# A change to a kernel

A Trainium2 kernel in raw Bass. Each change is traced through the code before it is run; then its result is given, and at the end why.

## The inputs

From the reference program:

~~~python
D_MODEL = 2048
BATCH = 1
SEQ = 256
DEPTH = 2
DEC_BATCH = 1
DEC_SEQ = 32
PAST_LEN = 512
CHUNK = 64
Q_BLOCK = 128
HEAD_DIM = 128
N_HEADS = D_MODEL // HEAD_DIM
H_A = N_HEADS // 2
KV_A = max(H_A // 4, 1)
H_B = N_HEADS - H_A
H_C = N_HEADS // 2
H_D = N_HEADS - H_C
IDX_HEADS = 8
IDX_DIM = 64
TOPK_MAX = 256
T5_BUCKETS = 32
T5_MAX_DIST = 128
D_LEFT_CHUNKS = 8
D_BAND_LEFT = D_LEFT_CHUNKS * CHUNK
D_REL_CLIP = 128
D_FF = 4 * D_MODEL
MIX_WIDTH = N_HEADS * HEAD_DIM
EVEN_SIZES = (H_A * HEAD_DIM, KV_A * HEAD_DIM, KV_A * HEAD_DIM, IDX_HEADS * IDX_DIM, IDX_DIM, IDX_HEADS,
              H_B * HEAD_DIM, H_B * HEAD_DIM, H_B * HEAD_DIM, H_B)
ODD_SIZES = (H_C * HEAD_DIM, H_C * HEAD_DIM, H_C * HEAD_DIM, H_D * HEAD_DIM, H_D * HEAD_DIM, H_D * HEAD_DIM)
EVEN_WIDTH = sum(EVEN_SIZES)
ODD_WIDTH = sum(ODD_SIZES)
N_EVEN = (DEPTH + 1) // 2
N_ODD = DEPTH // 2
EPS = 1e-6
NEG_INF = -1e30
F32 = jnp.float32
kernel_name = "hybrid_streaming_encoder_step"
~~~

The reference program's inputs, by name, type and shape:

~~~text
x_prompt: float32 [1, 256, 2048]
x_sample: float32 [1, 32, 2048]
cache_a_k: float32 [1, 1, 512, 2, 128]
cache_a_v: float32 [1, 1, 512, 2, 128]
cache_a_kidx: float32 [1, 1, 512, 64]
cache_b_k: float32 [1, 1, 512, 8, 128]
cache_b_v: float32 [1, 1, 512, 8, 128]
cache_b_logf: float32 [1, 1, 512, 8]
cache_c_k: float32 [1, 1, 512, 8, 128]
cache_c_v: float32 [1, 1, 512, 8, 128]
cache_d_k: float32 [1, 1, 512, 8, 128]
cache_d_v: float32 [1, 1, 512, 8, 128]
attn_norm: float32 [2, 2048]
mlp_norm: float32 [2, 2048]
w_in_even: float32 [1, 2048, 5200]
w_out_even: float32 [1, 2048, 2048]
w_in_odd: float32 [1, 2048, 6144]
w_out_odd: float32 [1, 2048, 2048]
a_q_norm: float32 [1, 128]
a_k_norm: float32 [1, 128]
b_q_norm: float32 [1, 128]
b_k_norm: float32 [1, 128]
forget_bias: float32 [1, 8]
t5_bias: float32 [32, 8]
d_q_norm: float32 [1, 128]
d_k_norm: float32 [1, 128]
d_rel_bias: float32 [1, 257, 8]
w_up: float32 [2, 2048, 8192]
w_down: float32 [2, 8192, 2048]
~~~

## The kernel

This version passes the check below. Parts that the changes do not touch are left out, as marked.

~~~python
from contextlib import ExitStack
import numpy as np
import concourse.bass as bass
from concourse import mybir
ALU = mybir.AluOpType
ACT = mybir.ActivationFunctionType
AX = mybir.AxisListType
F32 = mybir.dt.float32
F32R = mybir.dt.float32r
P = 128
D = 2048
KT = D // P
TP, TS = 256, 32
T = TP + TS
L = 512 + TS
PAST = 512
# ... lines 17 to 20 left out
IDX_H, IDX_D = 8, 64
SMALL = IDX_D + IDX_H + H
# ... lines 23 to 67 left out
QUADS = [(ph, g) for ph, n in (("A", 3), ("B", 4), ("D", 4)) for g in range(n)]
WINDOWS = {ph: s[-1] + {"A": 3, "B": 4, "C": 5, "D": 4}[ph] for ph, s in START.items()}
IN_WINDOWS, OUT_WINDOWS = IN_B * CH, OUT_G * HALF_CH
W_DOTS_S, W_FOLD, W_DOTS, W_V_A, W_PICK, W_LF = 2, 4, 4, 16, 12, 13
# ... lines 72 to 78 left out
WIDE = TP + P
# ... lines 80 to 93 left out
def build(nc, ins, outs):
    with ExitStack() as ctx:
# ... lines 96 to 98 left out
        def sem(name):
            if name not in sems:
                sems[name] = ctx.enter_context(nc.semaphore(name))
            return sems[name]
# ... lines 103 to 116 left out
        proj = sb("proj", [P, 24, T])
        acc = sb("acc", [P, 4 * T])
        tmp = sb("tmp", [P, 4 * T])
        scr = sb("scr", [P, 10320])
        rinv = sb("rinv", [P, T])
        ident = sb("ident", [P, P])
        ones = sb("ones", [P, P])
        upto = sb("upto", [P, P])
        fold = sb("fold", [P, TS])
        rep = sb("rep", [TS, P])
# ... lines 127 to 147 left out
        ps = ctx.enter_context(nc.psum_tensor("ps", [P, 8, 512], F32))
        flat = ps[:, :, :].rearrange("p b n -> p (b n)")
# ... lines 150 to 154 left out
        def q_tiles(ph, h, n=1):
            at = h if ph in "AC" else 16 + h
            return proj[:, at:at + n, :]
        def k_tile(ph, h):
            return proj[:, 8 + h, :] if ph in "AC" else k_bd[:, h, :]
        def pair_squares(ph, i):
            return sqs_dq[i % 2] if ph in "BD" and i >= 4 else sqs[i % 2]
        def v_tile(ph, h):
            return proj[:, 10 + h, :] if ph == "A" else proj[:, 16 + h, :] if ph == "C" else v_bd[:, h, :]
        def norm_pair(ph, i):
            if ph == "A":
                return proj[:, 2 * i:2 * i + 2, :]
            return k_bd[:, 2 * i:2 * i + 2, :] if i < 4 else proj[:, 8 + 2 * i:10 + 2 * i, :]
        def s3(at, a, b):
            return scr[:, at:at + a * b].rearrange("p (a b) -> p a b", a=a)
        pt = [scr[:, 640 * i:640 * i + 640] for i in range(2)]
        sqs = [acc[:, 2 * T * i:2 * T * (i + 1)].rearrange("p (f t) -> p f t", f=2) for i in range(2)]
        spread_rows = tmp[:, 0:4 * T].rearrange("p (f t) -> p f t", f=4)
        def spread_pair(ph, i):
            return spread_quad(ph, i // 2)[:, 2 * (i % 2):2 * (i % 2) + 2, :]
        def spread_quad(ph, g):
            return spread_rows if ph == "A" or g < 2 else proj[:, 12:16, :] if g == 2 else proj[:, 8:12, :]
        def spread_count(ph, g):
            return 16 * (QUADS.index((ph, g)) + 1)
        sqs_dq = [scr[:, 2 * T * i:2 * T * (i + 1)].rearrange("p (f t) -> p f t", f=2) for i in range(2)]
        squares_dim = [v_bd[:, 0:2, :], v_bd[:, 2:4, :]]
        probs = [tmp[:, 544 * i:544 * i + 544] for i in range(2)]
        addend = [acc[:, 544 * i:544 * i + 544] for i in range(2)]
        v_new, k_past, v_past = {}, {}, {}
        for ph in PH:
            n = PH[ph]["nkv"]
            m = 2 if ph == "A" else 4
            at, k_at, v_at = {"A": (1280, 2048, 3072), "B": (4096, 1280, 7168), "C": (1280, 4352, 6400),
                              "D": (4096, 1280, 7168)}[ph]
            v_new[ph] = scr[:, at:at + 3 * n * HD].rearrange("p (b h d) -> p b h d", b=3, h=n)
# ... lines 190 to 196 stand in the diff
        sel, sel_s = s3(8896, 2, TP), scr[:, 9408:9408 + L]
        later_m, mask_c, mask_cn = scr[:, 8448:8576], scr[:, 8576:8960], scr[:, 8960:8992]
        xs = [acc[:, 0:640], scr[:, 0:640]]
        ys = [tmp[:, 0:640], scr[:, 640:1280]]
        zs = [scr[:, 8992:9632], scr[:, 9632:10272]]
        small = proj[0:SMALL, 16, :]
        def rows_out(ph, n):
            return (xs if ph == "C" else probs)[n % 2][:, 0:HD]
        def mixed_at(ph, n):
            return ps[:, 7, P:2 * P] if n >= H and ph != "A" else ps[:, 7, 0:P]
        mean_sq, correction = scr[:, 0:T], scr[:, T:2 * T]
        block = ctx.enter_context(nc.Block())
        landed = [sem(f"raw_landed{i}") for i in range(CH)]
        x_landed = [sem(f"x_landed{i}") for i in range(CH)]
        START_ORDER = ((0, 0, 2), (1, 2, 6), (2, 6, 8), (3, 8, 8))
        POOL_PAIRS = 5
        high_ready, low_ready, chunk_used = sem("high_ready"), sem("low_ready"), sem("chunk_used")
        evacuated = sem("banks_evacuated")
        squared, hid_high_ready, hid_low_ready = sem("squared"), sem("hid_high_ready"), sem("hid_low_ready")
        x_high_ready, x_low_ready = sem("x_high_ready"), sem("x_low_ready")
        sum_ready, ss_ready, ln_done, rinv_ready = sem("sum_ready"), sem("ss_ready"), sem("ln_done"), sem("rinv_ready")
        mean_ready = sem("mean_ready")
        low_sums, summed = sem("low_sums"), sem("summed")
        consts = sem("consts")
# ... lines 221 to 225 left out
        def _(sp):
            w = ins["w"]
            for kk in range(CH):
                sp.dma_start(raw[:, kk, :], w[kk, :, :]).then_inc(landed[kk], 16)
                sp.dma_start(resid[:, CK * kk:CK * kk + CK, :], ins["x"][:, CK * kk:CK * kk + CK, :])\
# ... lines 231 to 237 left out
        def _(pe):
# ... lines 239 to 268 left out
            def group(n, odd, moving, tiles=GF, rows=P, ready=None, apart=False, lead=0, window=None):
                if not isinstance(n, int) or n >= 2:
                    pe.wait_ge(evacuated, n - 1 + lead)
                for kk in range(CH):
# ... lines 273 to 275 left out
                    for k2 in range(CK):
                        k = kk * CK + k2
                        high, low = moving(k)
                        for f in range(tiles):
                            at = (k2 * GF + f) * P
                            out = ps[0:rows, 2 * odd + f, 0:T]
                            wh = w_high[:, kk % 2, at:at + rows]
                            end = k == KT - 1
                            out_low = ps[0:rows, 4 + 2 * odd + f, 0:T] if apart else out
                            pe.matmul(out, wh, high, start=k == 0, stop=end and apart)
                            pe.matmul(out_low, wh, low, start=k == 0 and apart, stop=False)
                            last = pe.matmul(out_low, w_low[:, kk % 2, at:at + rows], high,
# ... lines 288 to 333 left out
            def norm_sums(ph, g):
# ... lines 335 to 337 left out
                elif ph == "A":
                    pe.wait_ge(sem("A_score_copied"), 1)
# ... lines 340 to 344 left out
                for j in range(heads_of(ph, g)):
                    last = pe.matmul(ps[TS * j:TS * j + TS, b, 0:T], ones[:, 0:TS],
                                     pair_squares(ph, 2 * g + j // 2)[:, j % 2, :], start=True, stop=True)
                last.then_inc(sem(ph + "_sums"), 1)
            def turn_v(ph, h):
# ... lines 350 to 365 left out
                pe.transpose(ps[:, b, 0:128], v[:, 0:128], ident[:, :])
                pe.transpose(ps[:, b, 128:256], v[:, 128:256], ident[:, :])
                pe.transpose(ps[0:TS, b, 256:384], v[:, 256:288], ident[:, :]).then_inc(sem(ph + "_v_turned"), 1)
# ... lines 369 to 376 left out
            def scores(ph, n):
# ... lines 378 to 385 left out
                if n < H:
# ... lines 387 to 390 left out
                    for (at, keys), queries in zip(HALVES, (q[:, P:TP], q[:, 0:P])):
                        last = pe.matmul(ps[:, b, at:at + keys], queries, k[:, 0:keys], start=True, stop=True)
                else:
# ... lines 394 to 400 left out
                    for j in range(4):
# ... lines 402 to 404 left out
                        pe.matmul(flat[32 * j:32 * j + 32, 2048:2048 + PAST], q, kp, start=True, stop=True)
                        last = pe.matmul(flat[32 * j:32 * j + 32, 2048 + PAST:2048 + L], q, k_tile(ph, kn)[:, TP:T],
                                         start=True, stop=True)
                last.then_inc(sem(ph + "_scored"), 1)
            def turn(ph, n):
# ... lines 410 to 413 left out
                if n < H:
                    pe.transpose(ps[:, 6, 0:128], p[:, 256:384], ident[:, :])
                    pe.transpose(ps[:, 6, 128:256], p[:, 0:128], ident[:, :])
                    pe.transpose(ps[:, 6, 256:384], p[:, 128:256], ident[:, :]).then_inc(sem(ph + "_turned"), 1)
                else:
                    for b in range(4):
                        pe.transpose(ps[:, 6, b * P:b * P + P], p[:, b * P:b * P + P], ident[:, :])
                    pe.transpose(ps[0:TS, 5, 384:512], p[:, PAST:L], ident[:, :]).then_inc(sem(ph + "_turned"), 1)
            def values(ph, n):
# ... lines 423 to 436 left out
                else:
                    u = n - H
                    pe.wait_ge(sem(ph + "_v_past"), 16 * (u + 1) if ph != "A" else 16)
                    if ph == "A":
# ... lines 441 to 443 left out
                        last = pe.matmul(ps[:, 7, 0:P], v_new[ph][0:TS, 2, u, :], w[0:TS, PAST:PAST + P],
                                         start=False, stop=True)
                    else:
                        for b in range(4):
                            for j in range(4):
                                at = b * P + TS * j
                                pe.matmul(ps[TS * j:TS * j + TS, 7, 0:HD], w[:, at:at + TS], v_past[ph][:, b, j, :],
                                          start=b == 0, stop=False)
                        for j in range(4):
                            at = PAST + TS * j
                            last = pe.matmul(ps[TS * j:TS * j + TS, 7, 0:HD], w[0:TS, at:at + TS],
                                             v_new[ph][0:TS, 2, 4 * u + j, :], start=False, stop=True)
                last.then_inc(sem(ph + "_mixed"), 1)
            def turn_mixed(ph, n):
                pe.wait_ge(sem(ph + "_rows_copied"), n - H + 1)
                pe.transpose(mixed_at(ph, n), rows_out(ph, n), ident[:, :]).then_inc(sem(ph + "_rows_turned"), 1)
            def attend(ph, w):
                for n in jobs_at(ph, w, 3):
                    if n >= H and ph in "BD":
                        turn_mixed(ph, n)
                for n in jobs_at(ph, w, 3, 2):
                    values(ph, n)
                for n in jobs_at(ph, w, 2, 1):
                    turn(ph, n)
                for n in jobs_at(ph, w):
                    scores(ph, n)
            def turn_iw():
                pe.wait_ge(evacuated, G_SMALL + 1)
                pe.transpose(ps[:, 6, 0:SMALL], small[:, 0:P], ident[0:SMALL, 0:SMALL])
                pe.transpose(ps[:, 6, SMALL:2 * SMALL], small[:, P:TP], ident[0:SMALL, 0:SMALL])
# ... lines 474 to 507 stand in the diff
                pe.wait_ge(sem("A_pt_copied"), H)
                pe.wait_ge(hid_low_ready, hid_at["A"] + H)
                pe.wait_ge(sem("B_v_copied"), H)
                pe.matmul(flat[:, 3072:3072 + PAST], rep[:, :], score_s[:, 0:PAST], start=True, stop=True)
                pe.matmul(flat[:, 3072 + PAST:3072 + L], rep[:, :], score_s[:, PAST:L], start=True, stop=True)\
                  .then_inc(sem("A_spread"), 1)
            def window_a(w):
                attend("A", w)
                prelude("A", w)
# ... lines 517 to 526 stand in the diff
                    forget()
                if w == W_SPREAD:
                    spread()
            def window_b(w):
                prelude("B", w)
                attend("B", w)
            def window_c(w):
                prelude("C", w)
                for n in jobs_at("C", w, 4):
                    if n >= H:
                        turn_mixed("C", n)
                for n in jobs_at("C", w, 3):
                    values("C", n)
                for n in jobs_at("C", w, 2):
                    if n < H:
                        later(n)
                    else:
                        turn_weights(n)
                for n in jobs_at("C", w):
                    sticks(n)
                early("D", w)
            def window_d(w):
                prelude("D", w)
                attend("D", w)
            def forget():
                pe.wait_ge(sem("B_lf"), 1)
                pe.wait_ge(sem("A_relu"), 10)
# ... lines 554 to 560 left out
                for j in range(4):
                    out = ps[32 * j:32 * j + 32, 4, 2 * H:2 * H + 2]
                    for b in range(4):
                        pe.matmul(out, ones[:, 0:TS], lf_past[:, b, j:j + 5:4], start=b == 0, stop=False)
                    pe.matmul(out, upto[0:TS, 0:TS], lf[0:TS, 2, j:j + 5:4], start=False, stop=True)
# ... lines 566 to 574 left out
                out = ps[0:H, 7, 0:TS]
                for a in range(4):
                    pe.matmul(out, lf_past[:, a, :], ones[:, 0:TS], start=a == 0, stop=False)
                pe.matmul(out, lf[0:TS, 2, :], upto[0:TS, 0:TS], start=False, stop=True).then_inc(sem("B_cum"), 1)
            def sticks(n):
                if n == 0:
                    pe.wait_ge(sem("C_v_copied"), H)
                if n < H:
# ... lines 583 to 585 left out
                    q, k = proj[:, n, :], proj[:, 8 + n, :]
                    pe.matmul(ps[:, b, 0:TP], k[:, 0:P], q[:, 0:TP], start=True, stop=True)
                    last = pe.matmul(ps[:, b, TP:TP + P], k[:, P:TP], q[:, P:TP], start=True, stop=True)
                else:
# ... lines 590 to 595 left out
                    for j in range(4):
                        h = 4 * u + j
                        q = proj[:, h, TP:T]
                        pe.matmul(flat[32 * j:32 * j + 32, 2048:2048 + PAST], q, k_past["C"][:, j, :], start=True, stop=True)
                        last = pe.matmul(flat[32 * j:32 * j + 32, 2048 + PAST:2048 + L], q, proj[:, 8 + h, TP:T],
# ... lines 601 to 613 left out
            def turn_weights(n):
# ... lines 615 to 619 left out
                for b in range(4):
                    pe.transpose(ps[:, 6, b * P:b * P + P], x[:, b * P:b * P + P], ident[:, :])
                pe.transpose(ps[0:TS, 5, 384:512], x[:, PAST:L], ident[:, :]).then_inc(sem("C_turned"), 1)
            pe.wait_ge(const_set, 1)
            pairs(G_INA, IN_A, X, x_tiles(0), apart=True, window=sum_after(0, 3))
            group(G_SMALL, G_SMALL % 2, X, tiles=1, rows=SMALL, apart=True)
# ... lines 626 to 636 left out
        def _(act):
            act.dma_start(gains[:, :, :], ins["gains"]).then_inc(sem("gains_landed"), 16)
# ... lines 639 to 698 left out
            def rsqrt(ph, g):
                at, rows = QUADS.index((ph, g)), TS * heads_of(ph, g)
# ... lines 701 to 704 left out
                act.activation(rs[0:rows, :], ps[0:rows, b, 0:T], ACT.Ln, bias=eps[0:rows, :], scale=1.0 / HD)\
                   .then_inc(sem(ph + "_ln"), 1)
                act.wait_ge(sem(ph + "_ln"), g + 1)
                act.activation(rs[0:rows, :], rs[0:rows, :], ACT.Exp, scale=-0.5).then_inc(sem("norm_rooted"), 1)
                act.wait_ge(sem("norm_rooted"), at + 1)
                act.dma_start(norm_rows[at, 0:rows // TS, :], rs[0:rows:TS, :]).then_inc(sem("norm_stored"), 16)
# ... lines 711 to 717 left out
            def copy_v(ph, h):
# ... lines 719 to 721 left out
                act.activation(v_new[ph][0:TS, 2, h, :], ps[0:TS, b, 256:384], ACT.Copy)\
# ... lines 723 to 745 left out
            def pt_copy(ph, n):
# ... lines 747 to 752 left out
                else:
                    act.activation(w[:, 0:512], ps[:, 6, 0:512], ACT.Copy)
                    act.activation(w[0:TS, 512:640], ps[0:TS, 5, 384:512], ACT.Copy).then_inc(sem(ph + "_pt_copied"), 1)
# ... lines 756 to 766 left out
                    f = f0 + 4 * (n - H)
                    act.activation(hid(True, f, 4)[:, :, TP:T], mixed_at(ph, n).rearrange("p (j t) -> p j t", j=4),
                                   ACT.Copy).then_inc(hid_high_ready, 1)
            def copy_rows(ph, n):
                act.wait_ge(sem(ph + "_mixed"), n + 1)
                if ph == "C":
                    act.activation(rows_out(ph, n), ps[:, 7, 0:HD], ACT.Copy).then_inc(sem(ph + "_rows_copied"), 1)
                else:
                    act.wait_ge(sem(ph + "_inv"), n - H + 1)
                    act.activation(rows_out(ph, n), ps[:, 7, 0:HD], ACT.Copy, scale=inv[:, n % 2, 0:1])\
                       .then_inc(sem(ph + "_rows_copied"), 1)
            def attend(ph, w):
                for n in jobs_at(ph, w, 3):
                    if n >= H and ph in "BD":
                        mixed_high(ph, n)
                for n in jobs_at(ph, w, 2, 1):
                    pt_copy(ph, n)
                for n in jobs_at(ph, w, 3, 2):
                    if n >= H and ph in "BD":
                        copy_rows(ph, n)
                    else:
                        mixed_high(ph, n)
            def dots_relu(x):
                act.wait_ge(sem("A_dots"), 3 + x)
                if x >= 2:
# ... lines 792 to 801 stand in the diff
                act.wait_ge(sem("B_lf_act"), 1)
                act.activation(lf_t[:, :, :], lf_t[:, :, :], ACT.Exp, scale=-1.0).then_inc(sem("B_lf_act"), 1)
                act.wait_ge(sem("B_lf_act"), 2)
                act.activation(lf_t[:, :, :], lf_t[:, :, :], ACT.Ln, bias=one[:, :]).then_inc(sem("B_lf_act"), 1)
            def before(ph):
                def run(w):
                    for n in jobs_at(ph, w, 1):
                        exps(ph, n)
                return run
            def window_a(w):
                prelude("A", w)
                if W_DOTS <= w < W_DOTS + 8:
                    dots_relu(w - W_DOTS)
                if W_DOTS_S <= w < W_DOTS_S + 2:
                    sample_relu(w - W_DOTS_S)
                if w == W_LF - 1:
                    forget()
                attend("A", w)
                early("B", w)
            def window_b(w):
                prelude("B", w)
                attend("B", w)
            def window_d(w):
                prelude("D", w)
                attend("D", w)
            def softplus_part(n):
# ... lines 828 to 833 left out
                act.activation(x, flat[:, at:at + w], ACT.Abs).then_inc(sem("C_act"), 1)
# ... lines 835 to 846 left out
            def copy_weights(n):
                act.wait_ge(sem("C_turned"), n - H + 1)
                y = ys[n % 2]
                act.activation(y[:, 0:PAST], ps[:, 6, 0:PAST], ACT.Copy)
                act.activation(y[0:TS, PAST:640], ps[0:TS, 5, 384:512], ACT.Copy).then_inc(sem("C_pt_copied"), 1)
# ... lines 852 to 870 left out
            act.dma_start(ident[:, :], ins["c_ident"]).then_inc(consts, 16)
            act.dma_start(upto[:, :], ins["c_upto"]).then_inc(consts, 16)
            act.dma_start(fold[:, :], ins["c_fold"]).then_inc(consts, 16)
            act.dma_start(rep[:, :], ins["c_rep"]).then_inc(consts, 16)
            act.dma_start(qk_gain[:, :], ins["qk_gain"]).then_inc(consts, 16)
            act.dma_start(fbias[:, :], ins["fbias"]).then_inc(consts, 16)
            act.dma_start(lf_past[:, :, :], ins["lf_past"]).then_inc(sem("B_lf_past"), 16)
            def low_copy(n, odd, tiles=GF, rows=P):
# ... lines 879 to 881 left out
                act.copy(tmp2[0:rows, 0:tiles, :], ps[0:rows, 4 + 2 * odd:4 + 2 * odd + tiles, 0:T]).then_inc(low_sums, 1)
# ... lines 883 to 893 left out
            low_copy(G_SMALL, G_SMALL % 2, 1, SMALL)
# ... lines 895 to 918 left out
        def _(dve):
            chain = [0]
            def link(ins_):
                chain[0] += 1
                ins_.then_inc(sem("dve_chain"), 1)
                dve.wait_ge(sem("dve_chain"), chain[0])
# ... lines 925 to 939 left out
            def evac_in(n, odd, at, i_norm=None):
                before(n, i_norm=i_norm)
                if at < H:
                    dve.scalar_tensor_tensor(proj[:, at:at + 2, :], ps[:, 2 * odd:2 * odd + 2, 0:T], SCALE, rb,
                                             ALU.mult, ALU.mult).then_inc(evacuated, 1)
                else:
                    dve.tensor_tensor(proj[:, at:at + 2, :], ps[:, 2 * odd:2 * odd + 2, 0:T], rb, ALU.mult)\
                       .then_inc(evacuated, 1)
                low(n + 1, 1)
            def evac_apart(n, odd, out, rows=P, first=False):
# ... lines 950 to 958 left out
                both = tmp2[0:rows, 0:tiles, :]
                dve.wait_ge(low_sums, n + 1)
                dve.tensor_tensor(both, ps[0:rows, 2 * odd:2 * odd + tiles, 0:T], both, ALU.add).then_inc(summed, 1)
                dve.wait_ge(summed, n + 1)
                dve.tensor_tensor(out, both, rinv[0:rows, :].unsqueeze(1).to_broadcast([rows, tiles, T]), ALU.mult)\
# ... lines 964 to 992 left out
            def norm(i):
# ... lines 994 to 997 left out
                link(dve.tensor_tensor(correction, rinv[:, :], rinv[:, :], ALU.mult))
                link(dve.scalar_tensor_tensor(correction, correction, -0.5, mean_sq, ALU.mult, ALU.mult))
                link(dve.scalar_tensor_tensor(rinv[:, :], correction, 1.5, rinv[:, :], ALU.add, ALU.mult))
# ... lines 1001 to 1006 left out
            def phase_beside(base, prev, window, windows):
                first, second = window
                for w in range(max(IN_WINDOWS, windows)):
                    first(w)
                    if w < IN_WINDOWS:
                        g, c = w // CH, base * CH + w + 2
                        if w % CH == CH - 1:
                            if g == 8:
                                dve.wait_ge(sem(prev + "_stored"), stored_at[prev])
                                if prev == "A":
                                    dve.wait_ge(sem("A_ik_moved"), 64)
                            dve.wait_ge(chunk_used, (base + g + 1) * CH)
                            out = v_bd[:, 2 * g:2 * g + 2, :] if g < 4 else k_bd[:, 2 * g - 8:2 * g - 6, :] if g < 8 \
                                else proj[:, 2 * g:2 * g + 2, :]
# ... lines 1021 to 1056 left out
            def logits(ph, n):
# ... lines 1058 to 1065 left out
                if ph == "B":
                    dve.wait_ge(sem("B_addend"), n + 1)
                    if n < H:
                        for i, (at, keys) in enumerate(HALVES):
                            last = dve.scalar_tensor_tensor(
                                p[:, at:at + keys], ps[:, 4 + n % 2, at:at + keys], cum_q[:, 1 - i, n:n + 1],
                                addend[n % 2][:, at:at + keys], ALU.add, ALU.add)
                    else:
                        last = dve.scalar_tensor_tensor(p[:, 0:L], flat[:, 2048:2048 + L],
                                                        cum_qs[:, n - H:n - H + 1], addend[n % 2][:, 0:L],
                                                        ALU.add, ALU.add)
                else:
# ... lines 1078 to 1083 left out
                    else:
                        last = dve.tensor_tensor(p[:, 0:L], flat[:, 2048:2048 + L], addend[n % 2][:, 0:L], ALU.add)
                last.then_inc(sem(ph + "_s_read"), 1)
                dve.wait_ge(sem(ph + "_s_read"), n + 1)
                if n < H:
                    for i, (at, keys) in enumerate(HALVES):
                        last = dve.tensor_reduce(nmax[:, r, i:i + 1], p[:, at:at + keys], AX.X, ALU.max, negate=True)
# ... lines 1091 to 1094 left out
            def normalize(ph, n):
# ... lines 1096 to 1101 left out
                link(dve.reciprocal(inv[:, r, 0:m], total[:, r, 0:m]))
# ... lines 1103 to 1130 left out
            def pick_round(c, score_ap, work_ap, rows, r, rounds):
                t8 = top8[0:rows, c, :]
                link(dve.max(t8, score_ap if r == 0 else work_ap))
                if r < rounds - 1:
                    link(dve.match_replace(work_ap, t8, score_ap if r == 0 else work_ap, -3e38))
            def pick_ties(c, score_ap, work_ap, sel_ap, eq_ap, rows, keep, out01, step):
                last, missing = top8[0:rows, c, 7:8], need[0:rows, c:c + 1]
                if step == 0:
                    link(dve.tensor_scalar(sel_ap, score_ap, last, None, ALU.is_gt, ALU.add, accum_out=missing))
                    link(dve.tensor_scalar(missing, missing, -1.0, float(keep), ALU.mult, ALU.add))
                    link(dve.tensor_scalar(eq_ap, score_ap, last, None, ALU.is_equal))
                if step == 1:
                    link(dve.tensor_tensor_scan(work_ap, eq_ap, eq_ap, 0.0, ALU.add, ALU.max))
                if step == 2:
                    link(dve.scalar_tensor_tensor(eq_ap, work_ap, missing, eq_ap, ALU.is_le, ALU.mult))
                    return dve.tensor_tensor(out01, sel_ap, eq_ap, ALU.add)
            def weigh_dots(x):
# ... lines 1148 to 1150 left out
                dve.wait_ge(sem("A_relu"), 3 + x)
                r = relu[x % 2]
                for u in range(2):
                    h = 2 * m + u
                    before_ = sel[:, 1 - i, :] if h == 0 else score[:, i, :]
                    ins_ = dve.scalar_tensor_tensor(score[:, i, :], r[:, u * TP:u * TP + TP], iwbf[:, i, h:h + 1],
                                                    before_, ALU.mult, ALU.add)
                    if u == 0:
                        link(ins_)
                ins_.then_inc(sem("A_weighted_p"), 1)
                dve.wait_ge(sem("A_weighted_p"), x + 1)
            def weigh_sample(u):
                dve.wait_ge(sem("A_relu"), 1 + u)
                dve.tensor_scalar(relu[u][:, 0:L], relu[u][:, 0:L], iw_s[:, u:u + 1], None, ALU.mult)\
                   .then_inc(sem("A_weighted"), 1)
            def copy_iw():
                dve.wait_ge(sem("A_iw_turned"), 1)
                dve.tensor_copy(iwbf[:, 0:2, :], ps[:, 6, 0:2 * SMALL].rearrange("p (i c) -> p i c", i=2)[:, :, IDX_D:SMALL])
                dve.tensor_copy(iwbf[0:TS, 2, :], ps[0:TS, 6, 2 * SMALL + IDX_D:3 * SMALL])
                dve.tensor_copy(iw_s[:, :], ps[:, 6, 3 * SMALL:3 * SMALL + 2]).then_inc(sem("A_iw_copied"), 1)
                dve.wait_ge(sem("A_iw_copied"), 1)
            def add_fbias():
                for b in range(3):
                    ins_ = dve.tensor_tensor(lf[:, b, :], iwbf[:, b, IDX_H:IDX_H + H], fbias[:, :], ALU.add)
                ins_.then_inc(sem("B_bf"), 1)
            def log_forget():
                dve.wait_ge(sem("B_bf"), 1)
                dve.wait_ge(sem("B_lf_act"), 3)
                dve.scalar_tensor_tensor(lf[:, :, :], lf[:, :, :], 0.0, lf_t[:, :, :], ALU.min, ALU.subtract)\
                   .then_inc(sem("B_lf"), 1)
            def copy_cum():
                dve.wait_ge(sem("B_cum"), 1)
                dve.tensor_copy(cum_q[:, :, :], ps[:, 4, 0:2 * H].rearrange("p (i h) -> p i h", i=2))
                dve.tensor_copy(cum_qs[:, :], ps[:, 4, 2 * H:2 * H + 2])
                dve.tensor_scalar(neg_cum[:, 0:TP], ps[0:H, 5, 0:TP], -1.0, None, ALU.mult)
                dve.tensor_scalar(neg_cum[:, TP:WIDE], ps[0:H, 5, 0:P], -1.0, None, ALU.mult)
                dve.tensor_scalar(neg_cum[:, WIDE:WIDE + L], flat[0:H, 3072:3072 + L], -1.0, None, ALU.mult)\
                   .then_inc(sem("B_cum_copied"), 1)
                dve.wait_ge(sem("B_cum_copied"), 1)
            def window_a(w):
                prelude("A", w)
                if w == 0:
                    copy_iw()
                if W_DOTS_S <= w < W_DOTS_S + 2:
# ... lines 1195 to 1201 stand in the diff
                if w == W_LF - 1:
                    add_fbias()
                if w == W_LF:
                    log_forget()
                if w == W_LF + 1:
                    copy_cum()
                attend("A", w)
                if W_PICK <= w < W_TIES:
                    for i in range(2):
                        pick_round(i, score[:, i, :], work[:, i, :], P, w - W_PICK, ROUNDS_P)
                if W_TIES <= w < W_TIES + 2:
                    i = w - W_TIES
                    chosen = sel[:, 1 - i, :]
                    for step in range(3):
                        ins_ = pick_ties(i, score[:, i, :], work[:, i, :], chosen, relu[1][:, 0:TP], P, TOP_P,
                                         chosen, step)
                    link(ins_)
                    dve.tensor_scalar(chosen, chosen, -1.0, -NEG, ALU.add, ALU.mult)\
                       .then_inc(sem("A_sel_p"), 1)
                for r in range(ROUNDS_S):
                    if W_PICK_S[r] == w:
                        pick_round(2, score_s, work_s, TS, r, ROUNDS_S)
                if W_TIES_S <= w < W_TIES_S + 3:
                    ins_ = pick_ties(2, score_s, work_s, sel_s[0:TS, :], equal_s, TS, TOP_S, score_s,
# ... lines 1226 to 1228 left out
                if w == W_SPREAD:
                    dve.wait_ge(sem("A_spread"), 1)
                    dve.tensor_scalar(sel_s, flat[:, 3072:3072 + L], -1.0, -NEG, ALU.add, ALU.mult)\
# ... lines 1232 to 1238 left out
            def keeps(n):
                at = 2048 + 512 * (n % 2)
                z = flat[:, at:at + 384]
                x, y, k = xs[n % 2][:, 0:384], ys[n % 2][:, 0:384], zs[n % 2][:, 0:384]
                dve.wait_ge(sem("C_softplus"), n + 1)
                link(dve.scalar_tensor_tensor(y, z, 0.0, x, ALU.max, ALU.add))
# ... lines 1245 to 1255 left out
            def powers(n):
                x, y, r = xs[n % 2], ys[n % 2], zs[n % 2]
                z = flat[:, 2048:2048 + L]
                new = slice(PAST, L)
                dve.wait_ge(sem("C_softplus"), n + 1)
                dve.wait_ge(sem("C_later"), n - 1 if n == H else H)
                link(dve.scalar_tensor_tensor(y[:, 0:L], z, 0.0, x[:, 0:L], ALU.max, ALU.add))
                link(dve.tensor_tensor(x[:, new], y[:, new], mask_cn, ALU.mult))
                link(dve.tensor_tensor_scan(r[:, new], x[:, new], x[:, new], 0.0, ALU.add, ALU.max))
                link(dve.tensor_tensor_scan(r[:, 0:PAST], y[:, 0:PAST], y[:, 0:PAST], 0.0, ALU.add, ALU.max))
                every = r[:, L - 1:L]
                dve.scalar_tensor_tensor(x[:, 0:PAST], z[:, 0:PAST], every, r[:, 0:PAST], ALU.subtract, ALU.subtract)
                link(dve.tensor_tensor(y[:, new], z[:, new], y[:, new], ALU.subtract))
                dve.scalar_tensor_tensor(x[:, new], y[:, new], every, r[:, new], ALU.subtract, ALU.add)\
                   .then_inc(sem("C_powers"), 1)
            def clear_weights(w):
                for n in jobs_at("C", w, 3, 1):
# ... lines 1273 to 1277 left out
                    else:
                        dve.tensor_tensor(x[:, PAST:L], x[:, PAST:L], mask_cn, ALU.mult).then_inc(sem("C_weighted"), 1)
# ... lines 1280 to 1292 left out
                prelude("C", w)
            dve.memset(eps[:, :], EPS)
            dve.memset(one[:, :], 1.0)
            dve.memset(lf[:, :, :], 0.0)
            dve.memset(iwbf[:, :, :], 0.0)
            dve.memset(ones[:, :], 1.0).then_inc(const_set, 1)
            dve.wait_ge(sem("gains_landed"), 16)
            for kk, j0, j1 in START_ORDER:
                low(0, kk)
                for j in range(j0, j1):
                    dve.wait_ge(x_landed[j // 2], 16)
                    gain_low(0, j, j + 1)
            for j in range(POOL_PAIRS, 8):
                r = resid[:, 2 * j:2 * j + 2, :]
                first = j == POOL_PAIRS
                link(dve.tensor_tensor(squares_dim[first], r, r, ALU.mult))
                if not first:
                    last = dve.tensor_tensor(squares_dim[1], squares_dim[1], squares_dim[0], ALU.add)
                    if j < 7:
                        link(last)
            last.then_inc(sem("dim_squares"), 1)
            for n in range(2):
                evac_apart(n, n % 2, proj[:, 2 * n:2 * n + 2, :], first=n == 0)
            for i in range(1, IN_A // 2):
                evac_apart(i * 2, 0, proj[:, bass.ds(i * 4, 2), :])
# ... lines 1318 to 1326 stand in the diff
            phase_beside(G_INB, "A", (before_chunk("A"), window_a), WINDOWS["A"])
            dve.wait_ge(evacuated, G_INB + IN_B)
            out_beside(G_OUT0, 0, (before_chunk("B"), window_b), WINDOWS["B"])
            last_half(G_OUT0, 0, 1)
            HH_BASE[0] = 2 * JOBS
            def quarter(base, lead, t, q, gain=None, last=False, i_norm=None):
                for j in range(8):
                    evac_up(base + q * QG + j, lead, (base + j) % 2, j, t * 32 + q * 8 + j,
                            i_norm=i_norm if j == 0 else None)
                for j in range(8):
                    evac_add(base + q * QG + 8 + j, (base + j) % 2, j, last=last and j == 7)
                    if gain is not None:
                        dve.wait_ge(evacuated, base + lead + q * QG + 8 + j + 1)
                        gain_low(gain, j, 8 * gain + j + 1)
            quarter(G_MLP0, E_OUT0, 0, 0, i_norm=1)
            for q in range(1, QUARTERS - 1):
                quarter(G_MLP0, E_OUT0, 0, q)
            quarter(G_MLP0, E_OUT0, 0, QUARTERS - 1, gain=2)
            phase_in(G_INC, IN_B, 2)
            dve.wait_ge(evacuated, G_INC + E_OUT0 + IN_B)
            phase_beside(G_IND, "C", (clear_weights, window_c), WINDOWS["C"])
            dve.wait_ge(evacuated, G_IND + E_OUT0 + IN_B)
            out_beside(G_OUT1, E_OUT0, (before_chunk("D"), window_d), WINDOWS["D"])
            last_half(G_OUT1, E_OUT0, 3)
            HH_BASE[0] = 4 * JOBS
# ... lines 1352 to 1356 left out
        def _(pool):
            chain = [0]
            def link(ins_):
                chain[0] += 1
                ins_.then_inc(sem("pool_chain"), 1)
                pool.wait_ge(sem("pool_chain"), chain[0])
            spare = acc[:, 2 * T:4 * T].rearrange("p (f t) -> p f t", f=2)
            def sum_squares(i, first_group=None):
                before = POOL_PAIRS + 8 * (i - 1) if i else 0
                for j in range(8 if i else POOL_PAIRS):
# ... lines 1367 to 1375 left out
                    else:
                        link(pool.tensor_tensor(spare, r, r, ALU.mult))
                        pool.wait_ge(sum_ready, before + j)
                        pool.tensor_tensor(acc2, acc2, spare, ALU.add).then_inc(sum_ready, 1)
            def load_quad(ph, u):
                pool.dma_start(k_past[ph], ins["k_past_" + ph][u]).then_inc(sem(ph + "_k_past"), 16)
            def load_quad_v(ph, u):
                pool.dma_start(v_past[ph], ins["v_past_" + ph][u]).then_inc(sem(ph + "_v_past"), 16)
            def bias(ph, n):
# ... lines 1385 to 1387 left out
                if ph == "B":
# ... lines 1389 to 1392 left out
                    else:
                        for j in range(4):
                            h = 4 * (n - H) + j
                            pool.dma_start(addend[n % 2][TS * j:TS * j + TS, 0:L],
                                           cum_rows[h:h + 1, WIDE:WIDE + L].to_broadcast([TS, L])).then_inc(landed_, 16)
                    return
                a, rows = (addend[n % 2][:, 0:WIDE], ins["bias_" + ph][n]) if n < H else \
                    (addend[n % 2][:, 0:L], ins[f"bias_{ph}_s"][n - H])
                pool.dma_start(a, rows).then_inc(landed_, 16)
            def masked(ph, n):
# ... lines 1403 to 1414 left out
                if ph == "B":
                    a, m = (a[:, P:WIDE], m[:, P:WIDE]) if n < H else (a[:, PAST:L], m)
                pool.tensor_tensor(a, a, m, ALU.add).then_inc(sem(ph + "_addend"), 1)
            def addends(ph, first, end):
                bias(ph, first)
                bias(ph, first + 1)
                for n in range(first, end):
                    if n < H or ph in "AB":
                        masked(ph, n)
                    if n + 2 < end:
                        bias(ph, n + 2)
            def addends_beside(ph):
                for n in range(2, H):
                    bias(ph, n)
                    if n > 2 and ph == "B":
                        masked(ph, n - 1)
                if ph == "B":
                    masked(ph, H - 1)
                bias(ph, H)
                if ph == "B":
                    masked(ph, H)
                bias(ph, H + 1)
                if ph == "B":
                    masked(ph, H + 1)
            def second_quad(ph):
                pool.wait_ge(sem(ph + "_scored"), H + 1)
                load_quad(ph, 1)
                pool.wait_ge(sem(ph + "_mixed"), H + 1)
                load_quad_v(ph, 1)
# ... lines 1444 to 1460 stand in the diff
            store("a_ik", small[0:IDX_D, :], "A_stored")
            pool.wait_ge(sem("B_lf"), 1)
            store("b_lf", lf[:, :, :], "B_stored")
            pool.wait_ge(sem("B_cum_copied"), 1)
            pool.dma_start(cum_rows[:, :], neg_cum[:, :]).then_inc(sem("B_rows"), 16)
            pool.wait_ge(evacuated, G_INB + 4)
            store("b_v", v_bd[:, :, :], "B_stored")
            addends("A", 0, H)
            pool.wait_ge(sem("A_s_read"), H)
            pool.wait_ge(sem("B_sums"), 2)
            bias("A", H)
            bias("A", H + 1)
            pool.wait_ge(sem("B_normed"), 4)
            store("b_k", k_bd[:, :, :], "B_stored")
            pool.wait_ge(sem("A_mixed"), H)
            masked("A", H)
            masked("A", H + 1)
            pool.wait_ge(sem("A_s_read"), JOBS)
            pool.dma_start(mask_b, ins["mask_b"]).then_inc(sem("B_masks"), 16)
            pool.dma_start(mask_bs, ins["mask_bs"]).then_inc(sem("B_masks"), 16)
            bias("B", 0)
            bias("B", 1)
            masked("B", 0)
            masked("B", 1)
# ... lines 1485 to 1491 left out
            pool.dma_start(later_m, ins["c_later"]).then_inc(sem("C_masks"), 16)
            pool.dma_start(mask_c, ins["mask_c"]).then_inc(sem("C_masks"), 16)
            pool.dma_start(mask_cn, ins["mask_cn"]).then_inc(sem("C_masks"), 16)
# ... lines 1495 to 1497 left out
            store("c_k", proj[:, 8:16, :], "C_stored")
            store("c_v", proj[:, 16:24, :], "C_stored")
# ... lines 1500 to 1518 left out
def kernel(**inputs):
# ... lines 1520 to 1533 left out
    cuts = _np.cumsum([H * HD, KV_A * HD, KV_A * HD, IDX_H * IDX_D, IDX_D, IDX_H, H * HD, H * HD, H * HD, H])
    aq, ak, av, iq, ik, iw, bq, bk, bv, bf = _np.split(wi, cuts[:-1], axis=1)
    narrow = _np.zeros((D, GF * P), f32)
    narrow[:, 0:SMALL] = _np.concatenate([ik, iw, bf], 1)
# ... lines 1538 to 1556 left out
    mask_cn = _np.tile((_np.arange(TS)[None, :] < _np.arange(TS)[:, None]).astype(f32), (4, 1))
# ... lines 1558 to 1562 left out
    j_t = _np.arange(P) % TS
    fold = (j_t[:, None] == _np.arange(TS)[None, :]).astype(f32)
    def quads_k(c):
        return c.transpose(1, 2, 0).reshape(2, -1, HD, PAST).transpose(0, 2, 1, 3)
# ... lines 1567 to 1569 left out
    arrays = {
# ... lines 1571 to 1577 left out
        "ik_past": a["cache_a_kidx"][0, 0].T,
        "k_past_A": ka.transpose(1, 0, 2, 3).reshape(HD, 2, PAST),
# ... lines 1580 to 1583 left out
        "c_fold": fold,
        "c_rep": fold.T,
        "mask_b": halves(causal)[:, 0:WIDE],
        "mask_bs": causal[PAST + j_t][:, PAST:L],
# ... lines 1588 to 1591 left out
    for ph, rows in (("A", a["t5_bias"][bucket].T), ("D", a["d_rel_bias"][0][clip].T)):
        near = rows[:, REL0 + s.T[:, 0:TP] - t.T[0:TP]]
# ... lines 1594 to 1597 left out
        arrays[f"bias_{ph}_s"] = rows[:, REL0 + s.T - t.T[PAST:L]].reshape(2, P, L)
# ... lines 1599 to 1603 left out
    shapes = {"y": (P, KT, T), "a_k": (P, 2, T), "a_v": (P, 2, T), "a_ik": (IDX_D, T), "b_lf": (P, 3, H)}
    shapes |= {f"{ph}_{kv}": (P, H, T) for ph in "bcd" for kv in "kv"}
    nc = _bacc.Bacc("TRN2", target_bir_lowering=False, num_devices=1)
    ins = {k: nc.dram_tensor("in_" + k, v.shape, _mybir.dt.from_np(v.dtype), kind="ExternalInput").ap() for k, v in arrays.items()}
    outs = {k: nc.dram_tensor("out_" + k, v, _mybir.dt.float32, kind="ExternalOutput").ap() for k, v in shapes.items()}
    build(nc, ins, outs)
    res = _run(nc, [{"in_" + k: v for k, v in arrays.items()}], core_ids=[0]).results[0]
    y = res["out_y"].transpose(2, 1, 0).reshape(T, D)
    def rows(name):
        return res["out_" + name].transpose(2, 1, 0)
    state = [rows("a_k"), rows("a_v"), res["out_a_ik"].T, rows("b_k"), rows("b_v"),
             res["out_b_lf"].transpose(1, 0, 2).reshape(3 * P, H)[0:T],
             rows("c_k"), rows("c_v"), rows("d_k"), rows("d_v")]
    parts = [y[0:TP][None], y[TP:T][None]]
    for cut in (slice(0, TP), slice(TP, T)):
        parts += [x[cut][None, None] for x in state]
    return tuple(_np.ascontiguousarray(x) for x in parts)
~~~

## The check

Each version is built for the chip and then run in the instruction-level simulator with its race detector on. The run must end, and the outputs must be finite and agree with the reference within bounds. A version can fail by a data race, a semaphore race, a deadlock, NaN or inf, wrong values, a read of memory that it has not written, or a refusal by the build. The simulator fills memory that was never written with NaN and refuses most reads of bytes that still belong to an earlier tile.

## Change 1, to the kernel above

~~~diff
--- before.py
+++ after.py
@@ -190,7 +190,7 @@
             k_past[ph] = s3(k_at, m, PAST)
             v_past[ph] = scr[:, v_at:v_at + m * PAST].rearrange("p (b h d) -> p b h d", b=4, h=m)
         mask_b, mask_bs = scr[:, 9216:9216 + WIDE], scr[:, 9600:9600 + TS]
-        ik_p, ik_s = s3(4096, 2, TP), s3(4608, 2, L)
+        ik_p, ik_s = scr[:, 4096:4096 + TP], scr[:, 4608:4608 + L]
         relu = [scr[:, 5696 + 544 * i:5696 + 544 * i + 544] for i in range(2)]
         score, work = s3(6784, 2, TP), s3(7296, 2, TP)
         score_s, work_s, equal_s = scr[0:TS, 7808:8352], scr[0:TS, 8352:8896], scr[0:TS, 7168:7168 + L]
@@ -474,34 +474,33 @@
                 pe.transpose(ps[0:TS, 6, 2 * SMALL:3 * SMALL], small[:, TP:T], ident[0:SMALL, 0:SMALL])
                 for j in range(4):
                     last = pe.matmul(ps[32 * j:32 * j + 32, 6, 3 * SMALL:3 * SMALL + 2], small[:, TP:T],
-                                     ident[0:SMALL, IDX_D + j:IDX_D + j + 5:4], start=True, stop=True)
+                                     ident[0:SMALL, IDX_D + 2 * j:IDX_D + 2 * j + 2], start=True, stop=True)
                 last.then_inc(sem("A_iw_turned"), 1)
             def dots(x):
                 i, m = x // 4, x % 4
-                pe.wait_ge(sem("A_relu"), max(2, x + 1))
-                pe.matmul(ps[:, 4 + x % 2, :], proj[:, 12 + m, i * P:i * P + P],
-                          ik_p.rearrange("p a b -> p (a b)"), start=True, stop=True).then_inc(sem("A_dots"), 1)
-            def sample_dots(u):
-                if u == 0:
-                    pe.wait_ge(sem("A_ik_set"), 1)
-                    pe.wait_ge(sem("A_ik_moved"), 64)
-                else:
-                    pe.wait_ge(sem("A_relu"), u)
-                for j in range(4):
-                    h = 4 * u + j
-                    q = proj[:, 12 + h // 2, TP:T]
-                    pe.matmul(flat[32 * j:32 * j + 32, 2048:2048 + PAST], q, ik_s[:, h % 2, 0:PAST],
-                              start=True, stop=True)
-                    last = pe.matmul(flat[32 * j:32 * j + 32, 2048 + PAST:2048 + L], q, ik_s[:, h % 2, PAST:L],
+                pe.wait_ge(sem("A_relu"), x + 2)
+                for r in range(2):
+                    rows = slice(IDX_D * r, IDX_D * r + IDX_D)
+                    last = pe.matmul(ps[:, 4 + r, 0:TP], proj[rows, 12 + m, i * P:i * P + P], ik_p[rows, :],
                                      start=True, stop=True)
                 last.then_inc(sem("A_dots"), 1)
-            def fold_quads():
+            def sample_dots():
+                pe.wait_ge(sem("A_ik_set"), 1)
+                pe.wait_ge(sem("A_ik_moved"), 64)
                 pe.wait_ge(sem("A_iw_copied"), 1)
+                for keys in (slice(0, PAST), slice(PAST, L)):
+                    for j in range(4):
+                        for r in range(2):
+                            rows, at = slice(IDX_D * r, IDX_D * r + IDX_D), 2048 + 1024 * r
+                            last = pe.matmul(flat[32 * j:32 * j + 32, at + keys.start:at + keys.stop],
+                                             proj[rows, 12 + j, TP:T], ik_s[rows, keys], start=True, stop=True)
+                last.then_inc(sem("A_dots"), 2)
+            def fold_heads():
                 for u in range(2):
                     pe.wait_ge(sem("A_weighted"), u + 1)
-                    pe.matmul(flat[0:TS, 3072:3072 + PAST], fold[:, :], relu[u][:, 0:PAST], start=u == 0, stop=u == 1)
-                    last = pe.matmul(flat[0:TS, 3072 + PAST:3072 + L], fold[:, :], relu[u][:, PAST:L],
-                                     start=u == 0, stop=u == 1)
+                    for c in range(4):
+                        last = pe.matmul(ps[32 * c:32 * c + 32, 6, 0:L // 4], fold[:, :],
+                                         relu[u][:, L // 4 * c:L // 4 * (c + 1)], start=u == 0, stop=u == 1)
                 last.then_inc(sem("A_scores_s"), 1)
             def spread():
                 pe.wait_ge(sem("A_chosen"), 1)
@@ -517,10 +516,10 @@
                 early("B", w)
                 if w == 0:
                     turn_iw()
-                if W_DOTS_S <= w < W_DOTS_S + 2:
-                    sample_dots(w - W_DOTS_S)
+                if w == W_DOTS_S:
+                    sample_dots()
                 if w == W_FOLD:
-                    fold_quads()
+                    fold_heads()
                 if W_DOTS <= w < W_DOTS + 8:
                     dots(w - W_DOTS)
                 if w == W_LF + 1:
@@ -792,10 +791,11 @@
                     act.wait_ge(sem("A_weighted_p"), x - 1)
                 else:
                     act.wait_ge(sem("A_scores_s"), 1)
-                act.activation(relu[x % 2][:, 0:512], ps[:, 4 + x % 2, :], ACT.Relu).then_inc(sem("A_relu"), 1)
+                act.activation(relu[x % 2][:, 0:512].rearrange("p (r s) -> p r s", r=2), ps[:, 4:6, 0:TP], ACT.Relu)\
+                   .then_inc(sem("A_relu"), 1)
             def sample_relu(u):
-                act.wait_ge(sem("A_dots"), 1 + u)
-                act.activation(relu[u][:, 0:L], flat[:, 2048:2048 + L], ACT.Relu).then_inc(sem("A_relu"), 1)
+                act.wait_ge(sem("A_dots"), 2)
+                act.activation(relu[u][:, 0:L], flat[:, 2048 + 1024 * u:2048 + 1024 * u + L], ACT.Relu).then_inc(sem("A_relu"), 1)
             def forget():
                 act.wait_ge(sem("B_bf"), 1)
                 act.activation(lf_t[:, :, :], lf[:, :, :], ACT.Abs).then_inc(sem("B_lf_act"), 1)
@@ -1195,7 +1195,9 @@
                     weigh_sample(w - W_DOTS_S)
                 if w == W_FOLD:
                     dve.wait_ge(sem("A_scores_s"), 1)
-                    dve.tensor_copy(score_s, flat[0:TS, 3072:3072 + L]).then_inc(sem("A_score_copied"), 1)
+                    for c in range(4):
+                        last = dve.tensor_copy(score_s[:, L // 4 * c:L // 4 * (c + 1)], ps[32 * c:32 * c + 32, 6, 0:L // 4])
+                    last.then_inc(sem("A_score_copied"), 1)
                     dve.wait_ge(sem("A_score_copied"), 1)
                 if W_DOTS <= w < W_DOTS + 8:
                     weigh_dots(w - W_DOTS)
@@ -1318,9 +1320,8 @@
                 evac_apart(i * 2 + 1, 1, proj[:, bass.ds(i * 4 + 2, 2), :])
             evac_apart(G_SMALL, G_SMALL % 2, proj[0:SMALL, 16:17, :], SMALL)
             dve.wait_ge(evacuated, G_SMALL + 1)
-            dve.wait_ge(sem("A_ik_zero"), 2)
-            dve.tensor_copy(ik_p[0:IDX_D, 0, :], small[0:IDX_D, 0:TP])
-            dve.tensor_copy(ik_s[0:IDX_D, 0, PAST:L], small[0:IDX_D, TP:T]).then_inc(sem("A_ik_set"), 1)
+            dve.tensor_copy(ik_p[0:IDX_D, :], small[0:IDX_D, 0:TP])
+            dve.tensor_copy(ik_s[0:IDX_D, PAST:L], small[0:IDX_D, TP:T]).then_inc(sem("A_ik_set"), 1)
             dve.wait_ge(sem("A_ik_set"), 1)
             dve.wait_ge(consts, 16 * NCONST)
             link(dve.tensor_scalar(qk_gain[:, 0:6:2], qk_gain[:, 0:6:2], SCALE, None, ALU.mult))
@@ -1444,17 +1445,14 @@
             def store(name, tile, done):
                 pool.dma_start(outs[name], tile).then_inc(sem(done), 16)
             sum_squares(0)
-            link(pool.memset(ik_p, 0.0))
-            pool.memset(ik_s, 0.0).then_inc(sem("A_ik_zero"), 2)
-            pool.wait_ge(sem("A_ik_zero"), 2)
-            pool.dma_start(ik_s[0:IDX_D, 0, 0:PAST], ins["ik_past"]).then_inc(sem("A_ik_moved"), 16)
-            pool.dma_start(ik_s[IDX_D:P, 1, 0:PAST], ins["ik_past"]).then_inc(sem("A_ik_moved"), 16)
+            pool.dma_start(ik_s[0:IDX_D, 0:PAST], ins["ik_past"]).then_inc(sem("A_ik_moved"), 16)
+            pool.dma_start(ik_s[IDX_D:P, 0:PAST], ins["ik_past"]).then_inc(sem("A_ik_moved"), 16)
             pool.dma_start(sel, ins["mask_d"].rearrange("p (i s) -> p i s", i=2)).then_inc(sem("A_chunk_mask"), 16)
             pool.dma_start(k_past["A"], ins["k_past_A"]).then_inc(sem("A_k_past"), 16)
             pool.dma_start(v_past["A"], ins["v_past_A"]).then_inc(sem("A_v_past"), 16)
             pool.wait_ge(sem("A_ik_set"), 1)
-            pool.dma_start(ik_p[IDX_D:P, 1, :], small[0:IDX_D, 0:TP]).then_inc(sem("A_ik_moved"), 16)
-            pool.dma_start(ik_s[IDX_D:P, 1, PAST:L], small[0:IDX_D, TP:T]).then_inc(sem("A_ik_moved"), 16)
+            pool.dma_start(ik_p[IDX_D:P, :], small[0:IDX_D, 0:TP]).then_inc(sem("A_ik_moved"), 16)
+            pool.dma_start(ik_s[IDX_D:P, PAST:L], small[0:IDX_D, TP:T]).then_inc(sem("A_ik_moved"), 16)
             pool.wait_ge(sem("A_normed"), 5)
             store("a_k", proj[:, 8:10, :], "A_stored")
             store("a_v", proj[:, 10:12, :], "A_stored")
~~~

### Trace

1. Hunks in order.
- `ik_p`, `ik_s` shrink from two zero-padded planes to one: `scr` 4096:4352 and 4608:5152.
- `turn_iw` takes identity columns `IDX_D + 2 * j` and the next one.
- `dots` makes two 64-row matmuls into banks 4 and 5 and waits `A_relu` at `x + 2`.
- `sample_dots` runs once at w=2, writes flat 2048:2592 and 3072:3616 (banks 4 to 7), and adds 2 to `A_dots`.
- `fold_heads` writes four quadrants of bank 6, 136 columns each.
- ACT relus read `ps[:, 4:6, 0:TP]` and `flat[:, 2048+1024u...]`.
- DVE copies the score in four pieces.
- The zeroing and `A_ik_zero` are removed on DVE and Pool; the DMAs go to the new views.

2. Are all bytes of the unpadded keys written? `ik_p` rows 0-63 come from the DVE copy and rows 64-127 from a Pool DMA of `small[0:IDX_D, 0:TP]`. `ik_s` columns 0:512 come from two DMAs of `ik_past`, and columns 512:544 from the DVE copy and a DMA. Every byte is written. Four DMAs add 16 each, so `A_ik_moved` reaches 64, and `sample_dots` waits for 64 and for `A_ik_set`. `dots` runs later on the same PE queue, so it inherits both waits.

3. Does removing the memset leave an unordered write? The memset and its wait went together. The DVE copies and the DMAs touch disjoint rows or columns: 0:PAST against PAST:L, and 0:IDX_D against IDX_D:P. The old memset ran at the same early point over a larger part of the same region, with only `sum_squares(0)` before it, so the space was not handed over by a wait inside the removed block. The printed early scratch, `mean_sq` and `correction`, ends at 576. No overlap appears.

4. Head order. Old block j, pass u held head 4u+j, with weights from columns j and j+4. New block j uses `proj[rows, 12 + j, TP:T]`; rows 64r hold head 2j+r. The weights are columns 2j and 2j+1, so `iw_s[32j.., u]` is head 2j+u. `sample_relu(u)` reads 2048+1024u, which is r=u. For j=3, r=1 this is head 7 on both sides. The two hunks agree.

5. For prefill, x=5 gives i=1, m=1. Bank 4 gets head 2 and bank 5 gets head 3. The ACT output viewed as `(r s)` with r=2 places them at columns 0:256 and 256:512. `weigh_dots` reads `u * TP` for h=2m+u. This matches.

6. Are counts right with one bank set instead of two? The two sample relus bring `A_relu` to 2, and prefill relu x brings it to 3+x. `dots(0)` waits 2, `dots(3)` waits 5 (relu 2 done), `dots(7)` waits 9 (relu 6 done). Each overwrite of banks 4 and 5 therefore follows the prior read. `A_dots` goes to 2, then `dots(x)` makes it 3+x, exactly what `dots_relu` waits for. `forget` still waits 10, the final count. The relu SBUF buffers remain guarded by `A_scores_s` for x=0 and 1 and by `A_weighted_p` after that.

7. Banks 6 and 7 are now written at w=2. Can an earlier reader still be there? `turn_iw` at w=0 waits `evacuated` at `G_SMALL + 1`; those evacuations follow `low_sums`, so the apart banks 4 to 7 are read. The transposed weights in bank 6 are read by `copy_iw`, and the new `A_iw_copied` wait in `sample_dots` orders that. DVE posts it at its w=0, before any DVE step that depends on sample dots, so no cycle forms in the printed lines.

8. Can another PE job write banks 6 or 7 between w=2 and the relu read for u=1? The bank choice in `norm_sums` is left out, but its A branch waits `A_score_copied`. PE produces the input to that copy at w=4 after `prelude`, so such a sum can only be issued later. `turn_v` for A starts about w=16. B's first value group is complete only after the first windows: with four chunks per group, at w=3. Nothing printed intrudes.

9. Row tiles. The Trainium skill's PSUM page says that writes from different row tiles of one tiling mode into one bank and quadrant at the same time collide. In `sample_dots`, r=0 uses banks 4 and 5, and r=1 uses banks 6 and 7. In `dots`, r selects bank 4 or 5. The interleaved row tiles never share a bank. Within one bank of `sample_dots` the rows are always the same and only the column tile 32j varies. The partition starts 0 and 64 for operands and 32j for outputs are tile positions that the skill's TensorE page allows. The last matmul's increment covers the earlier ones, since matmuls complete in program order.

10. `fold_heads` accumulates u=0, then u=1, with starts interleaved over c. Does one start clear another's written bits? Per the skill's PSUM page, the clear covers the bank and only the written quadrants. Quadrant c gets one start and then one accumulate, so each sum survives. The 4 × 136 columns cover 544. Bank 6 was last read by `sample_relu(1)`, and `A_weighted` at 2 follows that read. Bits left by the sample dots are cleared by the start.

11. The DVE copies read `ps[32c:32c+32, 6, 0:136]` and write rows 0-31 at 136c. Both sides start on a quadrant, span 32 partitions, and have one PSUM input. The order gives keys 0..543 contiguously. `fold` yields out[t] = the sum over j of relu[32j+t], so row t is right in every quadrant. The last copy carries the increment, and DVE waits for it. Later writers of bank 6 wait on `A_score_copied` in the A branch.

12. ACT reads two banks in one instruction, with 256 columns of each and 512 elements out; element counts match. PE does not write those banks until `A_relu` rises. In window 4, PE issues the fold and then `dots(0)`. ACT waits `A_scores_s` and then reads, while DVE copies bank 6, a different bank.

13. The riskiest new access is the w=2 write of banks 6 and 7. It is closed by `pe.wait_ge(sem("A_iw_copied"), 1)`, by the earlier evacuation wait and by the placement of `norm_sums`. The residual doubt is in the left-out bank selections and in any left-out use of `A_ik_zero`. The forecast is that the version passes.

Verdict before the run: it passes the check (chance of passing: 86 in 100).

### Result

The version failed with a data race.

~~~text
PsumBankConflict: PSUM bank conflict (core 0): PE WRITE(ps) and the earlier Activation READ(ps) both use PSUM bank 6, partitions 0-31, and nothing orders them: the earlier instruction is Activation instruction #79 and engine PE is only synchronized with Activation instructions through #77.
Prior Instruction I-20411 : ACT Activation wait:S[A_dots]>=2 out=[dt.float32@scr_set+6240:[[10320, 128], [1, 544]]] in=[dt.float32@ps_set+3072:[[4096, 128], [1, 544]], 0, 1, 0] func=ActivationFunctionType.Relu  update:S[A_relu]++1
Current Instruction I-1134 :  PE Matmult wait:S[A_weighted]>=1 out=[dt.float32@ps_set+3072:[[4096, 32], [1, 136]]] in=[dt.float32@scr_set+5696:[[10320, 128], [1, 136]], dt.float32@fold_set:[[32, 128], [1, 32]]] start_tensor_calc=True stop_tensor_calc=False tile_size=(128, 32) tile_position=(0, 0) 
~~~

## Trying a fix

The current instruction is the first PE fold matmul in `fold_heads`, writing bank 6, partitions 0-31, after `A_weighted` >= 1. The earlier one is Activation #79, `sample_relu(1)`, reading `ps` offset 3072 for 544 columns, banks 6 and 7. The first `A_weighted` increment follows only `A_relu` at 1, the relu of u=0, so nothing holds the fold behind the second relu. The change set this off: `sample_relu` used to read flat 2048 for both passes, away from the fold, and now u=1 reads from 3072, while the fold wait stayed `u + 1`. Step 10 credits `A_weighted` at 2, which only the u=1 folds wait for. This repair puts that count before the first fold; waiting for 2 in `fold_heads` keeps the new banks and also guards both inputs.

~~~diff
--- before.py
+++ after.py
@@ -498,5 +498,5 @@
             def fold_heads():
                 for u in range(2):
-                    pe.wait_ge(sem("A_weighted"), u + 1)
+                    pe.wait_ge(sem("A_weighted"), 2)
                     for c in range(4):
                         last = pe.matmul(ps[32 * c:32 * c + 32, 6, 0:L // 4], fold[:, :],
~~~

`weigh_sample(1)` waits for `A_relu` at 2, so `A_weighted` at 2 lies behind both sample reads and all four quadrants may be overwritten. No cycle is added: DVE reaches that count without the fold, and the old loop waited for 2 before it ended. The printed counts of `dots` and its relus hold. The remaining risk is a left-out user of bank 6 or 7, or a second fault that this stop hid, and it looks small. Chance of passing: 88 in 100.

The patched version passed the check.

The run confirms that the wait for `A_weighted` at 2 removes the reported conflict and that no second fault shows; the patched version was not run on a chip. It cures the fault and keeps the whole change. The u=0 folds can no longer overlap the second sample relu, which is the fault removed, nor its weighting, which was no fault in bank 6. A wait for `A_relu` at 2 before the loop, with `u + 1` kept inside it, would hold back less, but no run tested it.

## Why change 1 failed

Two engines may not touch one PSUM bank and quadrant with nothing ordering them. The rule comes from the message and from the Trainium skill's PSUM page.

Before the change, the sample scores of both passes lay in banks 4 and 5 and the fold wrote banks 6 and 7, so a wait of 1 was enough for the first fold.

By that page a chip would be harmed if the two overlap: `PSUM_COLLISION`, wrong data for the reader, and the matmul could also replace scores not yet read.

The trace in hindsight. Step 10 went wrong. It said "Bank 6 was last read by `sample_relu(1)`, and `A_weighted` at 2 follows that read", but it took the loop's last wait as if it stood before the loop. Running `u + 1` for u=0 against `dve.wait_ge(sem("A_relu"), 1 + u)` shows the gap.

Step 13 named the w=2 write of banks 6 and 7 as riskiest and missed the reuse of bank 6 at w=4. It also placed the remaining doubt in left-out lines, while the fault stands in printed ones, and the patched version passed with those lines as they were.

Step 8 leaned on left-out window contents, such as when `early("B", w)` first turns B's values; its "about w=16" for A has the printed `W_V_A` of 16 behind it.

To carry over. When a change makes an engine use a PSUM bank and quadrant that a loop on another engine writes later, check that the loop's first write there is ordered after that use. A wait in a later pass of the loop does not order the first write.
